# A change to a kernel

A Trainium2 kernel in Tile. Each change is traced through the code before it is run; then its result is given, and at the end why.

## The inputs

From the reference program:

~~~python
D_MODEL = 1024
BATCH = 1
SEQ = 512
DEPTH = 1
MEM_LEN = 256
POOL_WIDTH = D_MODEL // 2
POOL_WINDOWS = (2, 4, 8, 16)
POOL_GROUPS = len(POOL_WINDOWS)
POOL_GROUP_WIDTH = POOL_WIDTH // POOL_GROUPS
DIFF_HEADS = 4
DIFF_HEAD_DIM = 64
DIFF_V_DIM = 2 * DIFF_HEAD_DIM
Q_WIDTH = DIFF_HEADS * 2 * DIFF_HEAD_DIM
ATTN_WIDTH = DIFF_HEADS * DIFF_V_DIM
MIX_WIDTH = POOL_WIDTH + ATTN_WIDTH
IN_PROJ_WIDTH = POOL_WIDTH + 2 * Q_WIDTH + ATTN_WIDTH + MIX_WIDTH
Q_BLOCK = 128
ROPE_THETA = 10000.0
CROSS_HEADS = 4
CROSS_HEAD_DIM = D_MODEL // CROSS_HEADS
D_FF = 4 * D_MODEL
NORM_EPS = 1e-6
NEG_BIG = -1e30
kernel_name = "hybrid_pool_diffattn_gated_block"
_drawn_inputs = setup_inputs
def setup_inputs(seed: int = 0) -> dict:
    key = jax.random.key(seed)
    ks = jax.random.split(key, 24)
    f32 = jnp.float32
    def nrm(k, shape, scale):
        return jax.random.normal(k, shape, f32) * scale
    def gain(k, shape):
        return 1.0 + 0.02 * jax.random.normal(k, shape, f32)
    L = DEPTH
    return {
        "x": jax.random.normal(ks[0], (BATCH, SEQ, D_MODEL), f32),
        "mem": jax.random.normal(ks[1], (BATCH, MEM_LEN, D_MODEL), f32),
        "g_mix": gain(ks[2], (L, D_MODEL)),
        "w_in": nrm(ks[3], (L, D_MODEL, IN_PROJ_WIDTH), D_MODEL ** -0.5),
        "w_pool": nrm(ks[4], (L, POOL_GROUPS, POOL_GROUP_WIDTH, POOL_GROUP_WIDTH), POOL_GROUP_WIDTH ** -0.5),
        "pool_scale": gain(ks[5], (L, POOL_WIDTH)),
        "lambda_q1": nrm(ks[6], (L, DIFF_HEAD_DIM), 0.1),
        "lambda_k1": nrm(ks[7], (L, DIFF_HEAD_DIM), 0.1),
        "lambda_q2": nrm(ks[8], (L, DIFF_HEAD_DIM), 0.1),
        "lambda_k2": nrm(ks[9], (L, DIFF_HEAD_DIM), 0.1),
        "g_subln": gain(ks[10], (L, DIFF_V_DIM)),
        "w_out": nrm(ks[11], (L, MIX_WIDTH, D_MODEL), MIX_WIDTH ** -0.5),
        "g_cross": gain(ks[12], (L, D_MODEL)),
        "g_mem": gain(ks[13], (L, D_MODEL)),
        "w_cq": nrm(ks[14], (L, D_MODEL, D_MODEL), D_MODEL ** -0.5),
        "w_ckv": nrm(ks[15], (L, D_MODEL, 2 * D_MODEL), D_MODEL ** -0.5),
        "w_co": nrm(ks[16], (L, D_MODEL, D_MODEL), D_MODEL ** -0.5),
        "g_mlp": gain(ks[17], (L, D_MODEL)),
        "w_up": nrm(ks[18], (L, D_MODEL, D_FF), D_MODEL ** -0.5),
        "w_down": nrm(ks[19], (L, D_FF, D_MODEL), D_FF ** -0.5),
        "g_final": gain(ks[20], (D_MODEL,)),
    }
def setup_inputs(seed=0):
    import zlib
    import numpy as np
    out = dict(_drawn_inputs(seed))
    spreads = {}
    factors = {'g_mix': 4.334,
     'pool_scale': 8.0,
     'lambda_q1': 6.903,
     'lambda_k2': 8.0,
     'g_subln': 24.222,
     'g_cross': 8.0,
     'g_mem': 8.0,
     'g_mlp': 12.853,
     'g_final': 8.795}
    for name, (base, spread) in spreads.items():
        noise = np.random.default_rng([zlib.crc32(name.encode()), seed]).standard_normal(out[name].shape)
        drawn = base * np.exp(spread * noise) if base else spread * noise
        out[name] = jnp.asarray(drawn.astype(out[name].dtype))
    for name, factor in factors.items():
        out[name] = (out[name] * factor).astype(out[name].dtype)
    return out
~~~

## The kernel

This version passes the check below.

~~~python
import heapq
import math
from contextlib import ExitStack, nullcontext
import numpy as np
import concourse.bass as bass
import concourse.tile as tile
from concourse import mybir
from concourse._compat import with_exitstack
F32 = mybir.dt.float32
F32R = mybir.dt.float32r
AF = mybir.ActivationFunctionType
ALU = mybir.AluOpType
AX = mybir.AxisListType
P = 128
T = 512
D = 1024
KC = D // P
NT = T // P
M = 256
MT = M // P
FF = 4096
NG = FF // (P * KC)
H = 4
EPS = 1e-6
LAM_INIT = 0.8 - 0.6 * math.exp(-0.3 * 0)
WINDOWS = (2, 4, 8, 16)
PAD = 16
START, SPACE, SOFTMAX, ATTEND, FINISH, POOLING = 20, 6, 15, 3, 6, 23
MEMIN, EARLY, LATE = 16, [4, 5, 6, 0, 1], [2, 7, 3]
WARM = 8
ON_POOL = (1, 3, 5, 7), (1, 3, 5)
STAT1, STATM, TURN = 16, 20, 5
RIGHT_START, RIGHT_SPACE = 12, 10
CO_ORDER = 0, 4, 1, 5, 2, 6, 3, 7
PARTS = "A11", "A12", "A21", "A22"
ORDER = "A11", "A12", "s1", "s2", "s3", "A22", "s4"
FIRST_ORDER = "A11", "s1", "A12", "s2", "s3", "A22", "s4"
PLAN = "k0 q0 q1 k1 q2 q3 g4 k2 g5 g6 k3 g7 u0 u1 u2 u3 g0 g1 g2 g3"
G_MIX, G_CROSS, G_MEM, G_MLP, PSCALE, GSUB, LAMS = 0, 8, 16, 24, 32, 36, 37
NG_COL = LAMS
NVEC = 4 * 64
COS, SIN, MASK, RCNT = 0, 512, 1024, 1536
NCST = RCNT + 4 * PAD
@with_exitstack
def block_kernel(ctx: ExitStack, tc: tile.TileContext, x0g, xT, memT, wv, wm, wst, wcq, wdn, wckv, wpool, vecs, csts, idn, gfin, out):
    nc = tc.nc
    ctx.enter_context(tc.manual_schedule(engines={mybir.EngineType.PE}))
    pool = ctx.enter_context(tc.tile_pool(name="sb", bufs=1))
    early = ExitStack()
    apool = early.enter_context(tc.tile_pool(name="early", bufs=1))
    mid, late = {}, {}
    psum = ctx.enter_context(tc.tile_pool(name="ps", bufs=1, space=bass.MemoryType.PSUM))
    nc.scalar.add_instruction(
        mybir.InstLoadActFuncSet(
            name=nc.get_next_instruction_name(), act_func_set_id=6, ins=[], outs=[],
            engine=mybir.EngineType.Activation,
        )
    )
    uid = [0]
    def nm(s):
        uid[0] += 1
        return f"{s}_{uid[0]}"
    EARLY_TAGS = ("at", "gate", "padu", "pad", "cst")
    LATE_TAGS = ("mraw", "mhl", "sums", "few")
    MID_TAGS = ("mfac", "mraw")
    def sb(tag, shape, bufs, dt=F32):
        if tag in MID_TAGS and not late:
            return mid["pool"].tile(shape, dt, tag=tag, name=nm(tag), bufs=bufs)
        p = apool if tag in EARLY_TAGS else late["pool"] if tag in LATE_TAGS else pool
        return p.tile(shape, dt, tag=tag, name=nm(tag), bufs=bufs)
    def tmp(dt=F32):
        return sb("tmp", [P, T], 10, dt)
    def small(n=1):
        return sb("small", [P, 4], 24)[:, :n]
    def pair(tag, bufs):
        return sb(tag, [P, 2, T], bufs, F32R)
    def ps(tag, bufs):
        return psum.tile([P, T], F32, tag=tag, name=nm(tag), bufs=bufs)
    def acc():
        return ps("acc", 2)
    def f(ap):
        return ap.bitcast(F32)
    V = nc.vector
    G = nc.gpsimd
    WPOOL = ()
    ROPE_E, MERGE_E, MLO_E, ZLO_E = G, G, G, G
    S = nc.scalar
    def mm3(o, lh, ll, rh, rl, start, stop):
        nc.tensor.matmul(o, lh, rh, start=start, stop=False)
        nc.tensor.matmul(o, lh, rl, start=False, stop=False)
        nc.tensor.matmul(o, ll, rh, start=False, stop=stop)
    def split(hi, lo, src, eng=V):
        S.copy(hi, src)
        eng.tensor_tensor(lo, src, f(hi), op=ALU.subtract)
    home = sb("vx", [P, 608], 1)
    vx = home[:, :NG_COL + T]
    vec = vx[:, :NG_COL]
    cst = sb("cst", [P, NCST], 1)
    nc.sync.dma_start(vx, x0g)
    cos_r = cst[:, COS:COS + T]
    sin_r = cst[:, SIN:SIN + T]
    mask = cst[:, MASK:MASK + T]
    ident = sb("ident", [P, P], 1)
    idle = tmp(mybir.dt.bfloat16)
    V.memset(idle, 0.0)
    warm = ps("acc", 2)
    for j in range(WARM):
        nc.tensor.matmul(warm, idle[:, :P], idle, start=j == 0, stop=j == WARM - 1)
    eps = home[:, 560:561]
    V.memset(eps, EPS)
    one_f = sb("onef", [P, P], 1)
    V.memset(one_f, 1.0)
    ones = sb("ones", [P, P], 1, F32R)
    V.tensor_copy(ones, one_f)
    blocks = []
    def add(src):
        blocks.append(src)
        return len(blocks) - 1
    raw, ready = {}, {}
    def fetch(key, src, tag, bufs):
        if key not in raw:
            raw[key] = sb(tag, [P, D], bufs)
            nc.sync.dma_start(raw[key], src)
        return raw[key]
    def part(key, name):
        return (wcq if key[0] == "cq" else wst)[4 * key[1] + PARTS.index(name)]
    def load(i):
        if i >= len(blocks):
            return
        key = blocks[i]
        if isinstance(key, tuple):
            name, n = key[2], 3 if key[0] == "cq" else 5
            if name in ("s1", "s3"):
                first, then = ("A22", "A21") if name == "s1" else ("A21", "A11")
                if key not in raw:
                    r = fetch(key, part(key, first), "mraw", n)
                    nc.gpsimd.dma_start(r, part(key, then), accum_op=ALU.add)
            elif name in PARTS:
                fetch(key, part(key, name), "mraw" if name == "A11" else "wraw", n if name == "A11" else 3)
        elif i < 2 and i not in raw:
            r = raw[i] = sb("wraw", [P, D], 3)
            nc.sync.dma_start(r[:, :T], blocks[i][:, :T])
            load_x(2 * i + 1)
            nc.sync.dma_start(r[:, T:], blocks[i][:, T:])
        else:
            fetch(i, blocks[i], "wraw", 3)
    def combined(key):
        if key[2] in ("s2", "s4"):
            r = raw[key[:2] + ("s1",)]
            V.tensor_tensor(r, r, raw[key[:2] + ("A11" if key[2] == "s2" else "A12",)], op=ALU.add)
            return r
        return raw[key]
    def prep(i):
        if i >= len(blocks) or i in ready:
            return
        load(i)
        r = combined(blocks[i]) if isinstance(blocks[i], tuple) else raw[i]
        if i in SPARE:
            hi, lo = (sb("mix", [P, 2, T], 8, F32R).rearrange("p a t -> p (a t)") for _ in range(2))
        elif i >= FIRST_UP and (i - FIRST_UP + 4) % 5 > 2:
            hi = sb("mhl", [P, D], 4, F32R)
            lo = sb("mhl", [P, D], 4, F32R)
        else:
            hi = sb("whi", [P, D], 3, F32R)
            lo = sb("wlo", [P, D], 3, F32R)
        if i == 0:
            V.tensor_copy(hi[:, :T], r[:, :T])
            V.tensor_tensor(lo[:, :T], r[:, :T], f(hi[:, :T]), op=ALU.subtract)
            split(hi[:, T:], lo[:, T:], r[:, T:])
        elif i == 1:
            for c in (slice(T), slice(T, D)):
                split(hi[:, c], lo[:, c], r[:, c])
        else:
            split(hi, lo, r, G if i in WPOOL else V)
        ready[i] = (hi, lo)
    def weights(i):
        far = 4 if i >= FIRST_UP else 0
        for j in range(i, i + 4 + far):
            if j < FIRST_CQ or (mid if j < FIRST_UP else late):
                load(j)
        for j in range(i, i + 3 + far // 2):
            if j < FIRST_CQ or (mid if j < FIRST_UP else late):
                prep(j)
        return ready.pop(i)
    def rsqrt(dst, ssum, scale, v, l, by=None):
        V.tensor_scalar(v, ssum, scale, EPS, op0=ALU.mult, op1=ALU.add)
        S.activation(l, ssum, AF.Ln, bias=eps, scale=scale)
        S.activation(dst, l, AF.Exp, scale=-0.5)
        S.activation(l, dst, AF.Square)
        V.scalar_tensor_tensor(l, l, -0.5, v, op0=ALU.mult, op1=ALU.mult)
        if by is not None:
            by(dst)
        V.scalar_tensor_tensor(dst, l, 1.5, dst, op0=ALU.add, op1=ALU.mult)
    def split_sq(sq, w, eng=V):
        hi = tmp(F32R)[:, :w]
        lo = tmp(F32R)[:, :w]
        split(hi, lo, sq, eng)
        return hi, lo
    def bcast_sum(o, hi, lo):
        nc.tensor.matmul(o, ones, hi, start=True, stop=False)
        nc.tensor.matmul(o, ones, lo, start=False, stop=True)
    def rstd_full(sp, scratch, w=T):
        o = ps("tr", 2)[:, :w]
        bcast_sum(o, *sp)
        r = sb("rstd", [P, w], 1) if w == T else sb("mrstd", [P, w + 48], 1)[:, :w]
        rsqrt(r, o, 1.0 / D, scratch, tmp()[:, :w])
        return r
    def rstd_rows(sp, n):
        hi, lo = sp
        o = ps("tr", 2)
        for i in range(n):
            c = slice(i * P, (i + 1) * P)
            nc.tensor.matmul(o[:, 2 * i:2 * i + 2], hi[:, c], ones[:, :2], start=True, stop=False)
            nc.tensor.matmul(o[:, 2 * i:2 * i + 2], lo[:, c], ones[:, :2], start=False, stop=True)
        r = sb("rrow", [P, 16], 2)[:, :2 * n]
        rsqrt(r, o[:, :2 * n], 1.0 / D, sb("rscr", [P, 8], 4)[:, :2 * n], sb("rscr", [P, 8], 4)[:, :2 * n])
        return r
    def accumulate(ss, k, src, w=T):
        if k == 0:
            S.activation(ss, src, AF.Square)
        else:
            sq = tmp()[:, :w]
            S.activation(sq, src, AF.Square)
            V.tensor_tensor(ss, ss, sq, op=ALU.add)
    def scaled(hi, lo, src, g):
        S.activation(hi, src, AF.Copy, scale=g)
        V.scalar_tensor_tensor(lo, src, g, f(hi), op0=ALU.mult, op1=ALU.subtract)
    clock = [0]
    due = []
    def after(steps, fn, *args):
        heapq.heappush(due, (clock[0] + steps, uid[0], fn, args))
        uid[0] += 1
    def run_due():
        while due and due[0][0] <= clock[0]:
            _, _, fn, args = heapq.heappop(due)
            fn(*args)
    def tick(n=1):
        for _ in range(n):
            clock[0] += 1
            run_due()
    def flush():
        while due:
            clock[0] = max(clock[0], due[0][0])
            run_due()
    def tile_mm(o, w, rhs, ks=range(KC), first=True, last=True):
        ks = list(ks)
        for n, k in enumerate(ks):
            c = slice(k * P, (k + 1) * P)
            mm3(o, w[0][:, c], w[1][:, c], rhs[k][0], rhs[k][1],
                first and n == 0, last and n == len(ks) - 1)
            tick()
    WU, WQ, WK, WGATE, WOUT, WCO = 0, 4, 8, 12, 20, 28
    base = {"u": WU, "q": WQ, "k": WK, "g": WGATE}
    plan = [(e[0], int(e[1])) for e in
            PLAN.split()]
    where = {}
    for k in range(4):
        where["v", k] = add(wv[k])
    for kind, m in plan:
        where[kind, m] = add(wm[base[kind] + m])
    for m in range(KC):
        where["out", m] = add(wm[WOUT + m])
    for m in range(KC):
        where["mk", m] = add(wckv[m])
    for half in range(2):
        for k in range(4):
            where["mv", half, k] = add(wckv[KC + 4 * half + k])
    FIRST_CQ = len(blocks)
    for n in range(2):
        for name in ORDER:
            where["cq", n, name] = add(("cq", n, name))
    for m in CO_ORDER:
        where["co", m] = add(wm[WCO + m])
    FIRST_UP = len(blocks)
    for g in range(NG):
        for n in (2 * g, 2 * g + 1):
            for name in FIRST_ORDER if n == 0 else ORDER:
                where["up", n, name] = add(("up", n, name))
        for m in range(KC):
            where["dn", g, m] = add(wdn[KC * g + m])
    SPARE = [where["dn", NG - 1, m] for m in (4, 6, 7)]
    def W(*key):
        return weights(where[key])
    xr = {0: vx[:, NG_COL:]}
    xg = {}
    ss = sb("ss", [P, T], 1)
    st = {}
    def load_x(k):
        xr[k] = tmp()
        nc.sync.dma_start(xr[k], xT[:, k, :])
    def x_in(k):
        pr = pair("xg", 8)
        scaled(pr[:, 0, :], pr[:, 1, :], xr[k], vec[:, G_MIX + k:G_MIX + k + 1])
        xg[k] = (pr[:, 0, :], pr[:, 1, :])
    load(0)
    x_in(0)
    prep(0)
    x_in(1)
    load_x(2)
    load(1)
    for k in range(4, KC):
        load_x(k)
        if k % 2:
            load(k // 2)
    nc.sync.dma_start(cst, csts)
    nc.sync.dma_start(ident, idn)
    def lambdas():
        lvec = tmp()[:, :NVEC]
        nc.gpsimd.dma_start(lvec, vecs)
        few = sb("lam", [P, 16], 1)
        lam, lsum, gsub = few[:, :4], few[:, 4:8], few[:, 8:9]
        for j in range(2):
            b = 128 * j
            V.tensor_tensor(lvec[:, b:b + 64], lvec[:, b:b + 64], lvec[:, b + 64:b + 128], op=ALU.mult)
            V.tensor_reduce(lsum[:, j:j + 1], lvec[:, b:b + 64], axis=AX.X, op=ALU.add)
            S.activation(lam[:, j:j + 1], lsum[:, j:j + 1], AF.Exp)
        V.tensor_tensor(lam[:, 2:3], lam[:, 0:1], lam[:, 1:2], op=ALU.subtract)
        V.tensor_scalar(lam[:, 3:4], lam[:, 2:3], LAM_INIT, None, op0=ALU.add)
        V.tensor_scalar(gsub, vec[:, GSUB:GSUB + 1], 1.0 - LAM_INIT, None, op0=ALU.mult)
        st["lam"], st["gsub"] = lam[:, 3:4], gsub
    def v_proj():
        o = [ps("sc", 3), ps("sc", 3), ps("sc", 3), ps("av", 1)]
        tbs = [slice(i * P, (i + 1) * P) for i in range(NT)]
        for b in range(4):
            wh, wl = W("v", b)
            for kk in range(2):
                k = 2 * b + kk
                if k not in xg:
                    x_in(k)
                c = slice(kk * T, (kk + 1) * T)
                for i, tb in enumerate(tbs):
                    nc.tensor.matmul(o[i], xg[k][0][:, tb], wh[:, c], start=k == 0, stop=False)
                for i, tb in enumerate(tbs):
                    nc.tensor.matmul(o[i], xg[k][1][:, tb], wh[:, c], start=False, stop=False)
                for i, tb in enumerate(tbs):
                    nc.tensor.matmul(o[i], xg[k][0][:, tb], wl[:, c], start=False, stop=k == KC - 1)
                accumulate(ss, k, xr[k])
        sp = split_sq(ss, T)
        def stats():
            r = rstd_full(sp, ss)
            st["rstd"] = r
            rr = rstd_rows(sp, NT)
            V.tensor_tensor(cos_r, cos_r, r, op=ALU.mult)
            V.tensor_tensor(sin_r, sin_r, r, op=ALU.mult)
            vs = []
            for i in range(NT):
                vh = sb("vr", [P, T], 8, F32R)
                vl = sb("vr", [P, T], 8, F32R)
                scaled(vh, vl, o[i], rr[:, 2 * i:2 * i + 1])
                vs.append((vh, vl))
            st["v"] = vs
            lambdas()
        after(3, stats)
    def qk_proj(which, h):
        o = acc()
        tile_mm(o, W(which, h), xg)
        a, b = tmp(), tmp()
        for j in range(4):
            S.copy(b[32 * (j ^ 1):32 * (j ^ 1) + 32, :], o[32 * j:32 * j + 32, :])
        V.tensor_tensor(a, o, cos_r, op=ALU.mult)
        ROPE_E.tensor_tensor(b, b, sin_r, op=ALU.mult)
        nc.gpsimd.tensor_tensor(a, a, b, op=ALU.add)
        s = pair("s", 6)
        top, bot = slice(0, 64), slice(64, 128)
        S.copy(s[top, 0, :], a[top, :])
        V.tensor_tensor(s[bot, 0, :], a[top, :], f(s[top, 0, :]), op=ALU.subtract)
        S.copy(s[bot, 1, :], a[bot, :])
        V.tensor_tensor(s[top, 1, :], a[bot, :], f(s[bot, 1, :]), op=ALU.subtract)
        st[which, h] = s
        if which == "k":
            z = pair("s", 6)
            nc.sync.dma_start(f(z[top, :, :]), f(s[bot, :, :]))
            nc.sync.dma_start(f(z[bot, :, :]), f(s[top, :, :]))
            st["z", h] = z
    def scores(h, i):
        q, k, z = st["q", h], st["k", h], st["z", h]
        n = P * (i + 1)
        tb = slice(i * P, (i + 1) * P)
        es, sm = [], small(2)
        for c in range(2):
            o = ps("sc", 3)
            nc.tensor.matmul(o[:, :n], q[:, c, tb], k[:, c, :n], start=True, stop=False)
            nc.tensor.matmul(o[:, :n], q[:, c, tb], z[:, c, :n], start=False, stop=True)
            e, mn = tmp(), small()
            with tc.high_priority():
                V.tensor_tensor_reduce(e[:, :n], o[:, :n], mask[:, T - n:], -0.125, 3.0e38,
                                       ALU.add, ALU.min, mn)
                S.activation(e[:, :n], e[:, :n], AF.Exp, bias=mn, scale=-1.0, accum_out=sm[:, c:c + 1])
            es.append(e)
        V.reciprocal(sm, sm)
        V.tensor_tensor(sm[:, 1:2], sm[:, 1:2], st["lam"], op=ALU.mult)
        S.activation(es[1][:, :n], es[1][:, :n], AF.Copy, scale=sm[:, 1:2])
        V.scalar_tensor_tensor(es[0][:, :n], es[0][:, :n], sm[:, 0:1], es[1][:, :n],
                               op0=ALU.mult, op1=ALU.subtract)
        after(SOFTMAX, flip, h, i, es[0])
    def flip(h, i, a):
        if i == 0:
            st["at", h] = (sb("at", [P, NT, T], 2, F32R), sb("at", [P, NT, T], 2, F32R))
        at = st["at", h]
        n = P * (i + 1)
        tr = ps("tr", 2)
        for b in range(i + 1):
            nc.tensor.transpose(tr[:, b * P:(b + 1) * P], a[:, b * P:(b + 1) * P], ident)
        src = tr[:, :n].rearrange("p (b t) -> p b t", t=P)
        split(at[0][:, :i + 1, i * P:(i + 1) * P], at[1][:, :i + 1, i * P:(i + 1) * P], src)
        if i == NT - 1:
            after(ATTEND, attend, h)
    def attend(h):
        at = st["at", h]
        o = ps("av", 1)
        e = slice(h * P, (h + 1) * P)
        for b in range(NT):
            vh, vl = st["v"][b]
            mm3(o[:, b * P:], vh[:, e], vl[:, e], at[0][:, b, b * P:], at[1][:, b, b * P:],
                b == 0, b == NT - 1)
        sq = tmp()
        S.activation(sq, o, AF.Square)
        sp = split_sq(sq, T)
        def finish():
            s = ps("tr", 2)
            bcast_sum(s, *sp)
            y = tmp()
            rsqrt(y, s, 1.0 / P, sq, tmp(),
                  lambda r: V.scalar_tensor_tensor(r, o, st["gsub"], r, op0=ALU.mult, op1=ALU.mult))
            merge(4 + h, y)
        after(FINISH, finish)
    gate, mixed, pooled = {}, {}, {}
    def gate_proj(m):
        o = acc()
        tile_mm(o, W("g", m), xg)
        g = sb("gate", [P, T], 3)
        V.tensor_tensor(g, o, st["rstd"], op=ALU.mult)
        t = tmp()
        S.activation(t, g, AF.Abs)
        S.activation(t, t, AF.Exp, scale=-1.0)
        S.activation(t, t, AF.Ln, bias=one_f[:, 0:1])
        V.scalar_tensor_tensor(g, g, 0.0, t, op0=ALU.min, op1=ALU.subtract)
        S.activation(g, g, AF.Exp)
        gate[m] = g
        if m in pooled:
            merge(m, pooled[m])
    def merge(m, y):
        eng = MERGE_E if m < 4 else V
        eng.tensor_tensor(y, y, gate.pop(m), op=ALU.mult)
        pr = pair("mix", 8)
        split(pr[:, 0, :], pr[:, 1, :], y, MLO_E if m < 4 else V)
        mixed[m] = (pr[:, 0, :], pr[:, 1, :])
    def pool_weights():
        r = sb("wraw", [P, D], 3)[:, :T]
        nc.sync.dma_start(r, wpool)
        p = pair("s", 6)
        split(p[:, 0, :], p[:, 1, :], r)
        st["wp"] = p
    def u_proj(g):
        if g == 0:
            pool_weights()
        w = WINDOWS[g]
        o = acc()
        tile_mm(o, W("u", g), xg)
        u = sb("padu", [P, PAD + T], 2)
        V.memset(u[:, :PAD], 0.0)
        V.tensor_tensor(u[:, PAD:], o, st["rstd"], op=ALU.mult)
        cur, step = u, 1
        while step < w:
            nxt = sb("pad", [P, PAD + T], 2)
            V.memset(nxt[:, :PAD], 0.0)
            nc.gpsimd.tensor_tensor(nxt[:, PAD:], cur[:, PAD:], cur[:, PAD - step:PAD + T - step], op=ALU.add)
            cur, step = nxt, 2 * step
        z = tmp()
        V.scalar_tensor_tensor(z[:, PAD:], cur[:, 2 * PAD:], 1.0 / w, u[:, 2 * PAD:],
                               op0=ALU.mult, op1=ALU.subtract)
        V.tensor_tensor(z[:, :PAD], cur[:, PAD:2 * PAD], cst[:, RCNT + PAD * g:RCNT + PAD * (g + 1)], op=ALU.mult)
        V.tensor_tensor(z[:, :PAD], z[:, :PAD], u[:, PAD:2 * PAD], op=ALU.subtract)
        sp = split_sq(z, T, ZLO_E)
        after(POOLING, pool_mix, g, sp)
    def pool_mix(g, sp):
        y = ps("tr", 2)
        c = slice(g * P, (g + 1) * P)
        mm3(y, st["wp"][:, 0, c], st["wp"][:, 1, c], sp[0], sp[1], True, True)
        if g % 2 == 0:
            st["pooled"] = sb("s", [P, 2, T], 6)
        t = st["pooled"][:, g % 2, :]
        S.activation(t, y, AF.Copy, scale=vec[:, PSCALE + g:PSCALE + g + 1])
        pooled[g] = t
        if g in gate:
            merge(g, t)
    v_proj()
    tiles = {"q": lambda m: qk_proj("q", m), "k": lambda m: qk_proj("k", m), "g": gate_proj, "u": u_proj}
    for n, (kind, m) in enumerate(plan):
        if n == 2:
            for j in range(H * NT):
                after(START + SPACE * j, scores, j // NT, j % NT)
        tiles[kind](m)
    res = {}
    def residual(m, o):
        t = res[m]
        V.tensor_tensor(t, o, t, op=ALU.add)
    def projection(key, rhs, early, late, done, between=None, order=range(KC)):
        held = []
        for m in order[:3]:
            w = W(key, m)
            o = ps("sc", 3)
            tile_mm(o, w, rhs, early, True, False)
            held.append((o, w))
        if between:
            between()
        for m, (o, w) in zip(order, held):
            tile_mm(o, w, rhs, late, False, True)
            done(m, o)
        for m in order[3:]:
            o = acc()
            tile_mm(o, W(key, m), rhs, early + late)
            done(m, o)
    def mem_in():
        mg = {}
        sm = sb("ssm", [P, M], 1)
        for k2 in range(KC // 2):
            t = st["mem"][k2 // 2][:, k2 % 2 * T:(k2 % 2 + 1) * T]
            pr = pair("s", 6)
            for kk in range(2):
                k = 2 * k2 + kk
                c = slice(kk * M, (kk + 1) * M)
                scaled(pr[:, 0, c], pr[:, 1, c], t[:, c], vec[:, G_MEM + k:G_MEM + k + 1])
                accumulate(sm, k, t[:, c], M)
                mg[k] = (pr[:, 0, c], pr[:, 1, c])
        st["mg"] = mg
        sp = split_sq(sm, M)
        def stats():
            st["mrstd"] = rstd_full(sp, sm, M)
            st["mrow"] = rstd_rows(sp, MT)
        after(STATM, stats)
    def mem_k(m):
        o = acc()[:, :M]
        tile_mm(o, W("mk", m), st["mg"])
        t = tmp()[:, :M]
        V.tensor_tensor(t, o, st["mrstd"], op=ALU.mult)
        if m % 2 == 0:
            st["mkp"] = pair("mix", 8)
        p, c = st["mkp"], slice((m % 2) * M, (m % 2 + 1) * M)
        split(p[:, 0, c], p[:, 1, c], t)
        st["mk", m] = (p[:, 0, c], p[:, 1, c])
    def mem_v(half):
        o = [acc(), acc()] if half else [ps("sc", 3), ps("sc", 3)]
        for b in range(4):
            wh, wl = W("mv", half, b)
            for kk in range(2):
                k = 2 * b + kk
                c = slice(kk * T, (kk + 1) * T)
                for i in range(MT):
                    tb = slice(i * P, (i + 1) * P)
                    mm3(o[i], st["mg"][k][0][:, tb], st["mg"][k][1][:, tb], wh[:, c], wl[:, c],
                        k == 0, k == KC - 1)
                    tick()
        for i in range(MT):
            p = pair("mix", 8)
            scaled(p[:, 0, :], p[:, 1, :], o[i], st["mrow"][:, 2 * i:2 * i + 1])
            st["mv", half, i] = (p[:, 0, :], p[:, 1, :])
    A, B = slice(0, M), slice(M, T)
    class Right(dict):
        def __init__(self, col, tag, bufs, tag2, bufs2):
            super().__init__((n, {}) for n in ("B11", "T1", "B21", "B22", "T2", "T3", "T4"))
            self.col, self.pair, self.pair2 = col, (tag, bufs), (tag2, bufs2)
            self.kept, self.half, self.rest = {}, None, []
        def parts(self, name, k, pr, c):
            self[name][k] = (pr[:, 0, c], pr[:, 1, c])
        def gain(self, m):
            return vec[:, self.col + m:self.col + m + 1]
        def add(self, m):
            k, t, g = m % 4, res[m], self.gain(m)
            x = tmp()
            pr = pair(*self.pair)
            if m < 4:
                S.activation(x, t, AF.Copy, scale=g)
                V.tensor_tensor(x[:, B], x[:, A], x[:, B], op=ALU.subtract)
                self.kept[k] = x[:, B]
                split(pr[:, 0, :], pr[:, 1, :], x)
                self.parts("B11", k, pr, A)
                self.parts("T1", k, pr, B)
                return
            S.activation(x, t, AF.Copy, scale=g)
            b12 = tmp()[:, :M]
            S.activation(b12, res[k][:, B], AF.Copy, scale=self.gain(k))
            y = tmp()
            V.scalar_tensor_tensor(y[:, A], x[:, B], -1.0, self.kept[k], op0=ALU.mult, op1=ALU.subtract)
            V.tensor_tensor(y[:, B], x[:, B], b12, op=ALU.subtract)
            p2 = pair(*self.pair2)
            split(p2[:, 0, :], p2[:, 1, :], y)
            self.parts("T2", k, p2, A)
            self.parts("T3", k, p2, B)
            self.parts("B21", k, pr, A)
            self.parts("B22", k, pr, B)
            if m < KC - 1:
                self.finish(k, x, y, pr)
            else:
                self.rest.append((k, x, y, pr))
        def finish(self, k, x, y, pr):
            split(pr[:, 0, :], pr[:, 1, :], x)
            V.scalar_tensor_tensor(y[:, A], y[:, A], -1.0, x[:, A], op0=ALU.mult, op1=ALU.subtract)
            if k % 2 == 0:
                self.half = pair(*self.pair2)
            c = slice(k % 2 * M, k % 2 * M + M)
            split(self.half[:, 0, c], self.half[:, 1, c], y[:, A])
            self.parts("T4", k, self.half, c)
        def last(self):
            for r in self.rest:
                self.finish(*r)
    ss1 = sb("ss", [P, T], 1)
    rcross = Right(G_CROSS, "xg", 8, "mfac", 6)
    def done_out(m, o):
        residual(m, o)
        accumulate(ss1, m, res[m])
    middle = ExitStack()
    def settle():
        flush()
        early.close()
        mid["pool"] = middle.enter_context(tc.tile_pool(name="mid", bufs=1))
        for m in range(KC):
            res[m] = sb("vr", [P, T], 8)
            nc.sync.dma_start(res[m], xT[:, m, :])
        st["mem"] = [sb("mraw", [P, D], 3) for _ in range(2)]
        for j, t in enumerate(st["mem"]):
            nc.sync.dma_start(t, memT[:, 4 * j:4 * j + 4, :])
        after(MEMIN, mem_in)
    projection("out", mixed, EARLY, LATE, done_out, settle)
    sp1 = split_sq(ss1, T)
    def stats1():
        r = rstd_rows(sp1, NT)
        st["r1"] = [r[:, 2 * i:2 * i + 1] for i in range(NT)]
        V.tensor_scalar(r, r, 1.0 / 16.0, None, op0=ALU.mult)
    after(STAT1, stats1)
    cross_o = {}
    def cross_scores(h, tag, bufs):
        es = []
        for j in range(NT // 2):
            o = ps(tag, bufs)
            for b in range(2):
                i = 2 * j + b
                tb = slice(i * P, (i + 1) * P)
                for c in range(2):
                    q, k = st["cq", 2 * h + c], st["mk", 2 * h + c]
                    mm3(o[:, b * M:(b + 1) * M], q[0][:, tb], q[1][:, tb], k[0], k[1], c == 0, c == 1)
            mx, sm = small(2), small(2)
            V.tensor_reduce(mx, o.rearrange("p (b m) -> p b m", b=2), axis=AX.X, op=ALU.max, negate=True)
            e = tmp()
            for b in range(2):
                c, r = slice(b * M, (b + 1) * M), st["r1"][2 * j + b]
                V.tensor_tensor(mx[:, b:b + 1], mx[:, b:b + 1], r, op=ALU.mult)
                S.activation(e[:, c], o[:, c], AF.Exp, bias=mx[:, b:b + 1], scale=r, accum_out=sm[:, b:b + 1])
            V.reciprocal(sm, sm)
            for b in range(2):
                c = slice(b * M, (b + 1) * M)
                V.tensor_scalar(e[:, c], e[:, c], sm[:, b:b + 1], None, op0=ALU.mult)
            es.append(e)
        st["p", h] = es
    def cross_transpose(h):
        pt = pair("mfac", 6), pair("mfac", 6)
        for j, e in enumerate(st["p", h]):
            tr = ps("tr", 2)
            for c in range(MT):
                for b in range(2):
                    nc.tensor.transpose(tr[:, (2 * c + b) * P:(2 * c + b + 1) * P],
                                        e[:, b * M + c * P:b * M + (c + 1) * P], ident)
            src = tr.rearrange("p (c t) -> p c t", c=MT)
            split(pt[0][:, :, j * M:(j + 1) * M], pt[1][:, :, j * M:(j + 1) * M], src)
        st["pt", h] = pt
    def cross_out(h):
        pt = st["pt", h]
        for dc in range(2):
            o = ps("av", 1) if (h, dc) in ((0, 0), (3, 1)) else acc()
            m = 2 * h + dc
            c = slice((m % 4) * P, (m % 4) * P + P)
            for i in range(MT):
                vh, vl = st["mv", m // 4, i]
                mm3(o, vh[:, c], vl[:, c], pt[0][:, i, :], pt[1][:, i, :], i == 0, i == MT - 1)
            pr = pair("xg", 8)
            split(pr[:, 0, :], pr[:, 1, :], o)
            cross_o[m] = (pr[:, 0, :], pr[:, 1, :])
    for m in range(KC):
        after(RIGHT_START + RIGHT_SPACE * m, rcross.add, m)
    after(RIGHT_START + RIGHT_SPACE * KC, rcross.last)
    for m in range(KC):
        mem_k(m)
    mem_v(0)
    mem_v(1)
    def seven(key, n, order, factors, finish):
        u, five = {}, None
        def plus(new, o, old):
            if new not in u:
                u[new] = tmp()
            V.tensor_tensor(u[new], o, u[old], op=ALU.add)
        for name in order:
            o = ps("sc", 3)
            block_product(W(key, n, name), factors[RIGHT[name]], o)
            if name == "A11":
                u["P1"] = tmp()
                S.copy(u["P1"], o)
            elif name == "s2":
                plus("U2", o, "P1")
            elif name == "s1":
                five = o
            elif name == "s3":
                plus("U3", o, "U2")
                plus("C22", five, "U3")
                u["U4"] = u["U2"]
                plus("U4", five, "U2")
                finish("22", u["C22"], -1.0)
            elif name == "A12":
                plus("C11", o, "P1")
                finish("11", u["C11"], 1.0)
            elif name == "A22":
                u["C21"] = u["U3"]
                plus("C21", o, "U3")
                finish("21", u["C21"], -1.0)
            elif name == "s4":
                u["C12"] = u["U4"]
                plus("C12", o, "U4")
                finish("12", u["C12"], 1.0)
    def two(t):
        return t.rearrange("p (j t) -> p j t", j=2)
    RIGHT = {"A11": "B11", "s2": "T2", "s1": "T1", "s3": "T3", "A12": "B21", "A22": "T4", "s4": "B22"}
    def block_product(w, rhs, o):
        for i in range(2):
            for k in range(4):
                e = slice((4 * i + k) * P, (4 * i + k + 1) * P)
                mm3(o[:, i * M:(i + 1) * M], w[0][:, e], w[1][:, e], *rhs[k], k == 0, k == 3)
                if k % 2:
                    tick()
    def quads(tag, bufs, store, j0):
        x, y = ((pair(tag, bufs), pair(tag, bufs)) for _ in range(2))
        for i in range(2):
            store(j0 + i, (x[0][:, i, :], x[1][:, i, :]))
            store(j0 + 2 + i, (y[0][:, i, :], y[1][:, i, :]))
        return {c: (q[0][:, :, h], q[1][:, :, h])
                for c, q, h in (("11", x, A), ("12", x, B), ("21", y, A), ("22", y, B))}
    def cross_query(n):
        def store(m, p):
            st["cq", m] = p
        q = quads("s", 6, store, 4 * n)
        def finish(c, t, sign):
            hi, lo = q[c]
            t = two(t)
            if sign > 0:
                split(hi, lo, t)
            else:
                S.activation(hi, t, AF.Copy, scale=sign)
                V.scalar_tensor_tensor(lo, t, sign, f(hi), op0=ALU.mult, op1=ALU.subtract)
        seven("cq", n, ORDER, rcross, finish)
    cross_query(0)
    after(2, cross_scores, 1, "acc", 2)
    after(7, cross_scores, 0, "acc", 2)
    after(23, cross_transpose, 1)
    after(26, cross_transpose, 0)
    cross_query(1)
    flush()
    cross_scores(3, "sc", 3)
    cross_out(1)
    cross_scores(2, "sc", 3)
    cross_transpose(3)
    cross_out(0)
    cross_out(3)
    after(2, cross_transpose, 2)
    after(7, cross_out, 2)
    right = Right(G_MLP, "mix", 8, "s", 6)
    def done_co(m, o):
        with tc.high_priority() if m in CO_ORDER[-2:] else nullcontext():
            residual(m, o)
            right.add(m)
        if m == KC - 1:
            right.last()
    def renew():
        flush()
        middle.close()
        late["pool"] = ctx.enter_context(tc.tile_pool(name="late", bufs=1))
    projection("co", cross_o, [0, 1, 2, 3, 6, 7], [4, 5], done_co, renew, CO_ORDER)
    sums = sb("sums", [P, 24], 1)
    rows = {}
    def square_sum(t, i, col):
        S.activation(tmp(), rows[t, i], AF.Square, accum_out=sums[:, col:col + 1])
    def turn(i, t):
        o = ps("tr", 2) if t % 2 else acc()
        for j in range(4):
            nc.tensor.transpose(o[:, j * P:(j + 1) * P], res[4 * i + j][:, t * P:(t + 1) * P], ident)
        rows[t, i] = sb("vr", [P, T], 8)
        S.copy(rows[t, i], o)
        square_sum(t, i, NT * i + t)
        if i and t == NT - 1:
            v = sums[:, :NT]
            V.tensor_tensor(v, v, sums[:, NT:2 * NT], op=ALU.add)
            V.tensor_scalar(v, v, 1.0 / D, EPS, op0=ALU.mult, op1=ALU.add)
            V.reciprocal(sums[:, 2 * NT:3 * NT], v)
    for i in range(2):
        for t in range(NT):
            after(TURN + NT * i + t, turn, i, t)
    def gather(t, i, o):
        y = rows[t, i]
        V.scalar_tensor_tensor(y, o, sums[:, 2 * NT + t:2 * NT + t + 1], y, op0=ALU.mult, op1=ALU.add)
    gf = []
    def norm(t):
        few = sb("few", [P, 8], 4)
        x, v, l, r = (few[:, j:j + 1] for j in range(4))
        c = 3 * NT + 2 * t
        V.tensor_tensor(x, sums[:, c:c + 1], sums[:, c + 1:c + 2], op=ALU.add)
        V.tensor_scalar(v, x, 1.0 / D, EPS, op0=ALU.mult, op1=ALU.add)
        S.activation(l, v, AF.Ln)
        S.activation(r, l, AF.Exp, scale=-0.5)
        V.tensor_tensor(l, r, r, op=ALU.mult)
        V.scalar_tensor_tensor(l, l, -0.5, v, op0=ALU.mult, op1=ALU.mult)
        V.scalar_tensor_tensor(r, l, 1.5, r, op0=ALU.add, op1=ALU.mult)
        for i in range(2):
            y = rows[t, i]
            if i:
                V.scalar_tensor_tensor(y, y, r, gf[0][:, T:], op0=ALU.mult, op1=ALU.mult)
            else:
                S.activation(y, y, AF.Copy, scale=r)
            queue = nc.scalar if t == NT - 1 and i == 0 else nc.sync
            queue.dma_start(out[t * P:(t + 1) * P, i * T:(i + 1) * T], y)
    def up_set(n, act, j0):
        q = quads("xg", 8, act.__setitem__, j0)
        def finish(c, t, sign):
            hi, lo = q[c]
            t = two(t)
            S.activation(t, t, AF.Relu, scale=sign)
            S.activation(t, t, AF.Square)
            split(hi, lo, t)
        seven("up", n, FIRST_ORDER if n == 0 else ORDER, right, finish)
    def down_part(o, t, act, ks, wt, first, last):
        for kk, k in enumerate(ks):
            e, c = slice(kk * T, (kk + 1) * T), slice(t * P, (t + 1) * P)
            mm3(o, act[k][0][:, c], act[k][1][:, c], wt[0][:, e], wt[1][:, e], first and kk == 0, last and kk == 1)
            tick()
    def down(g, act):
        for i in range(2):
            ws = []
            for h in range(2):
                o = [ps("tr", 2) if h else acc() for _ in range(2)]
                for b in range(4):
                    if not h:
                        ws.append(W("dn", g, 4 * i + b))
                    for t in range(2):
                        down_part(o[t], 2 * h + t, act, (2 * b, 2 * b + 1), ws[b], b == 0, b == 3)
                for t in range(2):
                    gather(2 * h + t, i, o[t])
    def last_down(g, act):
        gf.append(sb("mraw", [P, D], 5))
        nc.sync.dma_start(gf[0], gfin)
        ws = {}
        for h in range(2):
            for i in range(2):
                o = [ps("tr", 2) if i else acc() for _ in range(2)]
                steps = [(b, t) for b in range(4) for t in range(2)]
                if h and i:
                    steps = [(b, t) for t in range(2) for b in range(4)]
                for b, t in steps:
                    if (i, b) not in ws:
                        ws[i, b] = W("dn", g, 4 * i + b)
                    down_part(o[t], 2 * h + t, act, (2 * b, 2 * b + 1), ws[i, b], b == 0, b == 3)
                    if b == 3:
                        r = 2 * h + t
                        with tc.high_priority():
                            gather(r, i, o[t])
                            square_sum(r, i, 3 * NT + 2 * r + i)
                            if i:
                                norm(r)
                            else:
                                V.tensor_tensor(rows[r, 0], rows[r, 0], gf[0][:, :T], op=ALU.mult)
    for g in range(NG):
        act = {}
        for n in (2 * g, 2 * g + 1):
            up_set(n, act, 4 * (n % 2))
        (last_down if g == NG - 1 else down)(g, act)
    flush()
def _mtiles(w):
    k, n = w.shape
    return w.reshape(k // P, P, n // P, P).transpose(2, 1, 0, 3).reshape(n // P, P, k)
def _ntiles(w):
    k, n = w.shape
    return (w.reshape(k // (2 * P), 2, P, n // T, T).transpose(3, 0, 2, 1, 4)
            .reshape(-1, P, 2 * T))
def _constants():
    c = np.zeros((P, NCST), np.float32)
    e = -np.arange(0, 64, 2, dtype=np.float32) / np.float32(64)
    inv = (10000.0 ** e.astype(np.float64)).astype(np.float32)
    ang = np.arange(T, dtype=np.float32)[:, None] * inv[None, :]
    cos, sin = np.cos(ang).T, np.sin(ang).T
    for j in range(4):
        c[32 * j:32 * j + 32, COS:COS + T] = cos
        c[32 * j:32 * j + 32, SIN:SIN + T] = sin if j % 2 else -sin
    q, k = np.arange(P)[:, None], np.arange(P)[None, :]
    c[:, MASK + T - P:MASK + T] = np.where(k > q, np.float32(-1e30), np.float32(0))
    for g, w in enumerate(WINDOWS):
        cnt = np.minimum(np.arange(PAD) + 1, w).astype(np.float32)
        c[:, RCNT + PAD * g:RCNT + PAD * (g + 1)] = np.float32(1) / cnt
    return c
def _layout(i):
    w_in = i["w_in"][0]
    col = lambda a: a.reshape(-1, P).T
    wm = np.concatenate(
        [_mtiles(w_in[:, :1536]), _mtiles(w_in[:, 2048:]), _mtiles(i["w_out"][0]),
         _mtiles(i["w_co"][0])])
    wst = (i["w_up"][0].reshape(2, 4, P, NG, 2, 2, 2, P).transpose(3, 4, 5, 0, 2, 6, 1, 7)
           .reshape(NG * 8, P, D))
    wcq = (i["w_cq"][0].reshape(2, 4, P, 2, 2, 2, P).transpose(3, 4, 0, 2, 5, 1, 6)
           .reshape(8, P, D))
    wdn = (i["w_down"][0].reshape(NG, 4, 2, P, 2, T).transpose(0, 4, 1, 3, 2, 5)
           .reshape(NG * KC, P, D))
    wckv = np.concatenate([_mtiles(i["w_ckv"][0][:, :D]), _ntiles(i["w_ckv"][0][:, D:])])
    lams = np.concatenate([i[n][0] for n in ("lambda_q1", "lambda_k1", "lambda_q2", "lambda_k2")])
    xT = i["x"][0].reshape(T, KC, P).transpose(2, 1, 0)
    gains = [col(i[n]) for n in ("g_mix", "g_cross", "g_mem", "g_mlp", "pool_scale", "g_subln")]
    return {
        "x0g": np.concatenate(gains + [xT[:, 0, :]], axis=1),
        "xT": xT,
        "memT": i["mem"][0].reshape(M, KC, P).transpose(2, 1, 0),
        "wv": _ntiles(w_in[:, 1536:2048]),
        "wm": wm,
        "wst": wst,
        "wcq": wcq,
        "wdn": wdn,
        "wckv": wckv,
        "wpool": i["w_pool"][0].transpose(1, 0, 2).reshape(P, T),
        "vecs": np.broadcast_to(lams, (P, NVEC)),
        "csts": _constants(),
        "idn": np.eye(P, dtype=np.float32),
        "gfin": np.broadcast_to(i["g_final"], (P, D)),
    }
def kernel(**inputs):
    import concourse.bacc as bacc
    from concourse.bass_utils import run_bass_kernel_spmd
    arrays = {n: np.ascontiguousarray(a) for n, a in
              _layout({k: np.asarray(v) for k, v in inputs.items()}).items()}
    nc = bacc.Bacc("TRN2", target_bir_lowering=False, num_devices=1)
    args = [nc.dram_tensor(n, a.shape, mybir.dt.from_np(a.dtype), kind="ExternalInput").ap()
            for n, a in arrays.items()]
    args.append(nc.dram_tensor("out", (T, D), F32, kind="ExternalOutput").ap())
    with tile.TileContext(nc, schedule_with_timeline_sim=True) as tc:
        block_kernel(tc, *args)
    r = run_bass_kernel_spmd(nc, [arrays], core_ids=[0])
    return np.ascontiguousarray(r.results[0]["out"].reshape(1, T, D))
~~~

## The check

Each version is built for the chip and then run in the instruction-level simulator with its race detector on. The run must end, and the outputs must be finite and agree with the reference within bounds. A version can fail by a data race, a semaphore race, a deadlock, NaN or inf, wrong values, a read of memory that it has not written, or a refusal by the build. The simulator fills memory that was never written with NaN and refuses most reads of bytes that still belong to an earlier tile. Tile gives a tile its slot at its first write; tiles of one tag take their slots in the order in which the code first writes them, while other ready work may be reordered; a deadlock over slots is found when the kernel is built.

## Change 1, to the kernel above

~~~diff
--- before.py
+++ after.py
@@ -34,6 +34,8 @@
 CO_ORDER = 0, 4, 1, 5, 2, 6, 3, 7
 PARTS = "A11", "A12", "A21", "A22"
 ORDER = "A11", "A12", "s1", "s2", "s3", "A22", "s4"
+CHAIN_ORDER = "A11", "s3", "s2", "A12", "s1", "A22", "s4"
+CHAIN_LIST = "A11", "s3", "s1", "s2", "A12", "A22", "s4"
 FIRST_ORDER = "A11", "s1", "A12", "s2", "s3", "A22", "s4"
 PLAN = "k0 q0 q1 k1 q2 q3 g4 k2 g5 g6 k3 g7 u0 u1 u2 u3 g0 g1 g2 g3"
 G_MIX, G_CROSS, G_MEM, G_MLP, PSCALE, GSUB, LAMS = 0, 8, 16, 24, 32, 36, 37
@@ -85,10 +87,10 @@
     WPOOL = ()
     ROPE_E, MERGE_E, MLO_E, ZLO_E = G, G, G, G
     S = nc.scalar
-    def mm3(o, lh, ll, rh, rl, start, stop):
-        nc.tensor.matmul(o, lh, rh, start=start, stop=False)
-        nc.tensor.matmul(o, lh, rl, start=False, stop=False)
-        nc.tensor.matmul(o, ll, rh, start=False, stop=stop)
+    def mm3(o, lh, ll, rh, rl, start, stop, free=False):
+        nc.tensor.matmul(o, lh, rh, start=start, stop=False, skip_group_check=free)
+        nc.tensor.matmul(o, lh, rl, start=False, stop=False, skip_group_check=free)
+        nc.tensor.matmul(o, ll, rh, start=False, stop=stop, skip_group_check=free)
     def split(hi, lo, src, eng=V):
         S.copy(hi, src)
         eng.tensor_tensor(lo, src, f(hi), op=ALU.subtract)
@@ -178,7 +180,7 @@
         for j in range(i, i + 4 + far):
             if j < FIRST_CQ or (mid if j < FIRST_UP else late):
                 load(j)
-        for j in range(i, i + 3 + far // 2):
+        for j in range(i, i + 3 + far // 4):
             if j < FIRST_CQ or (mid if j < FIRST_UP else late):
                 prep(j)
         return ready.pop(i)
@@ -274,7 +276,7 @@
     FIRST_UP = len(blocks)
     for g in range(NG):
         for n in (2 * g, 2 * g + 1):
-            for name in FIRST_ORDER if n == 0 else ORDER:
+            for name in FIRST_ORDER if n == 0 else CHAIN_LIST:
                 where["up", n, name] = add(("up", n, name))
         for m in range(KC):
             where["dn", g, m] = add(wdn[KC * g + m])
@@ -682,14 +684,14 @@
         mem_k(m)
     mem_v(0)
     mem_v(1)
-    def seven(key, n, order, factors, finish):
+    def seven(key, n, order, factors, finish, bank={}):
         u, five = {}, None
         def plus(new, o, old):
             if new not in u:
                 u[new] = tmp()
             V.tensor_tensor(u[new], o, u[old], op=ALU.add)
         for name in order:
-            o = ps("sc", 3)
+            o = bank.get(name) or ps("sc", 3)
             block_product(W(key, n, name), factors[RIGHT[name]], o)
             if name == "A11":
                 u["P1"] = tmp()
@@ -715,14 +717,16 @@
                 u["C12"] = u["U4"]
                 plus("C12", o, "U4")
                 finish("12", u["C12"], 1.0)
+    own = []
     def two(t):
         return t.rearrange("p (j t) -> p j t", j=2)
     RIGHT = {"A11": "B11", "s2": "T2", "s1": "T1", "s3": "T3", "A12": "B21", "A22": "T4", "s4": "B22"}
-    def block_product(w, rhs, o):
+    def block_product(w, rhs, o, onto=False):
         for i in range(2):
             for k in range(4):
                 e = slice((4 * i + k) * P, (4 * i + k + 1) * P)
-                mm3(o[:, i * M:(i + 1) * M], w[0][:, e], w[1][:, e], *rhs[k], k == 0, k == 3)
+                mm3(o[:, i * M:(i + 1) * M], w[0][:, e], w[1][:, e], *rhs[k],
+                    not onto and i == 0 and k == 0, i == 1 and k == 3, True)
                 if k % 2:
                     tick()
     def quads(tag, bufs, store, j0):
@@ -772,12 +776,13 @@
         middle.close()
         late["pool"] = ctx.enter_context(tc.tile_pool(name="late", bufs=1))
     projection("co", cross_o, [0, 1, 2, 3, 6, 7], [4, 5], done_co, renew, CO_ORDER)
+    own.extend(acc() for _ in range(2))
     sums = sb("sums", [P, 24], 1)
     rows = {}
     def square_sum(t, i, col):
         S.activation(tmp(), rows[t, i], AF.Square, accum_out=sums[:, col:col + 1])
     def turn(i, t):
-        o = ps("tr", 2) if t % 2 else acc()
+        o = ps("tr", 2)
         for j in range(4):
             nc.tensor.transpose(o[:, j * P:(j + 1) * P], res[4 * i + j][:, t * P:(t + 1) * P], ident)
         rows[t, i] = sb("vr", [P, T], 8)
@@ -814,15 +819,40 @@
                 S.activation(y, y, AF.Copy, scale=r)
             queue = nc.scalar if t == NT - 1 and i == 0 else nc.sync
             queue.dma_start(out[t * P:(t + 1) * P, i * T:(i + 1) * T], y)
+    def chained(key, n, factors, finish):
+        x, y, w = ps("sc", 3), own[n % 2], ps("sc", 3)
+        u, seven = tmp(), tmp()
+        for name in CHAIN_ORDER:
+            o = x if name in ("A11", "A12") else w if name in ("s3", "A22") else y
+            block_product(W(key, n, name), factors[RIGHT[name]], o, name in ("s2", "A12", "s1", "A22", "s4"))
+            if name == "A11":
+                S.copy(y, x)
+            elif name == "s3":
+                S.copy(seven, w)
+            elif name == "s2":
+                S.copy(u, y)
+            elif name == "A12":
+                finish("11", x, 1.0)
+            elif name == "s1":
+                V.tensor_tensor(seven, y, seven, op=ALU.add)
+                finish("22", seven, -1.0)
+            elif name == "A22":
+                V.tensor_tensor(u, w, u, op=ALU.add)
+                finish("21", u, -1.0)
+            elif name == "s4":
+                finish("12", y, 1.0)
     def up_set(n, act, j0):
         q = quads("xg", 8, act.__setitem__, j0)
         def finish(c, t, sign):
             hi, lo = q[c]
-            t = two(t)
-            S.activation(t, t, AF.Relu, scale=sign)
-            S.activation(t, t, AF.Square)
-            split(hi, lo, t)
-        seven("up", n, FIRST_ORDER if n == 0 else ORDER, right, finish)
+            r = two(tmp())
+            S.activation(r, two(t), AF.Relu, scale=sign)
+            S.activation(r, r, AF.Square)
+            split(hi, lo, r)
+        if n:
+            chained("up", n, right, finish)
+        else:
+            seven("up", n, FIRST_ORDER, right, finish, {"A11": own[1], "s2": own[0]})
     def down_part(o, t, act, ks, wt, first, last):
         for kk, k in enumerate(ks):
             e, c = slice(kk * T, (kk + 1) * T), slice(t * P, (t + 1) * P)
@@ -832,7 +862,7 @@
         for i in range(2):
             ws = []
             for h in range(2):
-                o = [ps("tr", 2) if h else acc() for _ in range(2)]
+                o = [ps("tr", 2) if h else ps("sc", 3) for _ in range(2)]
                 for b in range(4):
                     if not h:
                         ws.append(W("dn", g, 4 * i + b))
@@ -846,7 +876,7 @@
         ws = {}
         for h in range(2):
             for i in range(2):
-                o = [ps("tr", 2) if i else acc() for _ in range(2)]
+                o = [ps("tr", 2) if i else ps("sc", 3) for _ in range(2)]
                 steps = [(b, t) for b in range(4) for t in range(2)]
                 if h and i:
                     steps = [(b, t) for t in range(2) for b in range(4)]
~~~

### Trace

1. Hunks in order.
 - Adds `CHAIN_ORDER` (use order) and `CHAIN_LIST` (load order).
 - `mm3` gains `free`, passed as `skip_group_check`.
 - `weights` prepares `far // 4` = 1 further block instead of 2.
 - The `up` blocks for n > 0 are listed by `CHAIN_LIST`.
 - `seven` takes a `bank` map; `own` is an empty list.
 - `block_product` starts only at i == 0, k == 0, or never with `onto`, and stops only at i == 1, k == 3.
 - `own` takes both `acc` banks after the `co` projection.
 - `turn` uses only tag `tr`.
 - `chained` is new: x and w in `sc`, y in `own[n % 2]`, u and seven in `tmp`.
 - `up_set` writes ReLU output to a fresh `tmp`.
 - `down` and `last_down` take `sc` where they took `acc`.

2. Does the chain compute the same four quarters? Old: U2 = P1 + s2T2, U3 = U2 + s3T3, C22 = U3 + s1T1, U4 = U2 + s1T1, C11 = P1 + A12B21, C21 = U3 + A22T4, C12 = U4 + s4B22. New: y gets P1 by `S.copy(y, x)`; `seven` = s3T3; y becomes U2 and is copied to u; x becomes C11; y becomes U4; `seven` = U4 + s3T3 = C22. Then w = s3T3 + A22T4, u = w + U2 = C21, and y = C12. The signs 1, -1, -1, 1 match. The algebra closes.

3. Does a matmul with start False add onto x and w? A11 starts x: the first matmul clears the bits of the whole 2 KiB bank and writes columns 0:256. At i = 1, k = 0 there is no start, the bits for 256:512 are clear, so it overwrites and sets them. A later block adds in all 512 columns. The PSUM page of the Trainium skill states both halves: clear per bank and quadrant, overwrite where the bit is clear. The `cross_query` blocks take the same path in fresh `sc` tiles and start each one.

4. Does it add onto y, seeded by ScalarE? The same page warns that an engine write never sets a bit and that a nonzero seed is lost where the bit is clear. So who sets them? n = 0 runs `seven(..., {"A11": own[1], "s2": own[0]})`, with `onto` False, so both banks are cleared once and all 512 columns on 128 partitions are set. From n = 1 (own[1]), n = 2 (own[0]) to n = 7 (own[1]), y is never started again. Does any other tile use those banks? After `own.extend`, `turn` uses `tr`, and `down` and `last_down` use `sc` and `tr`; no `acc()` remains. The bits stay set and the seeds survive.

5. PSUM slots: acc 2 + sc 3 + tr 2 + av 1 = 8 banks. `own[1]` is written before `own[0]`; with two slots and two tiles, that reversal blocks nothing once the last `co` accumulators are read. `chained` holds two of three `sc` slots; `down` holds two at h = 0, each released by `gather`. In n = 0, s1 waits in `sc` until s3 while A12 and s3 take the other two (s2 is in own[0]). It fits.

6. Load order against use order. Local positions: A11 0, s3 1, s1 2, s2 3, A12 4, A22 5, s4 6. Use goes 0, 1, 3, 4, 2, 5, 6. `weights(0)` prepares 0..3, `weights(1)` adds 4, `weights(3)` adds 5 and 6 and pops 3, `weights(4)` adds 7 and pops 4. `weights(2)` then covers 2..5: 3 and 4 are no longer in `ready`, so `prep(3)` and `prep(4)` run again. Is that harmful? `combined` for s2 executes `V.tensor_tensor(r, r, raw[... "A11"], op=ALU.add)` a second time, spoiling the raw s1 tile.

7. Who reads raw s1 afterwards? Only s2 and s4. s1 was split in `prep(2)` before the first s2, and s4 in `prep(6)` during `weights(3)`, earlier than the repeat. Their hi and lo tiles are separate. The repeated results go into `ready[3]` and `ready[4]`, which nobody pops. The next set uses other keys. Values are intact; the repeat only costs time and lengthens lifetimes.

8. Do the longer lifetimes block slots? `mraw` (5): before the repeat of an even set, A11, s3, s1, A11', s3', s1' are loaded; s3's slot is free after its prep, so six tiles fit. `wraw` (3), even set: 4, 5 and 11 are loaded before 4 is re-read, so three fit. Odd set: 11 is held until its repeat in `weights(9)`; 12 and 14 take the others; 15 follows prep 12 and 16 follows prep 14. 17 waits for a slot, but nothing before the repeat needs 17: the preps ahead of it reach only 14. No cycle.

9. Split tiles: s1 is held while s2 and A12 are used. When all three lie in `whi`, they are three tiles for three slots; when s1 and s2 lie in `mhl`, two pairs fit four slots. The unread repeats release at their write. They come after block 14 or earlier in write order, whose data is present, so the tensor queue keeps moving.

10. The last set, n = 7: its lookahead reaches `dn` blocks 14..18 in load, and preps up to 14 before the repeat. `SPARE` blocks (m = 4, 6, 7) are prepared from `weights(15)` on, after `right` has been read for the last time. The `mix` slots are free by then.

11. Order of accesses on y: `S.copy(u, y)` reads before s1 writes; `V.tensor_tensor(seven, y, seven...)` reads before s4 writes; `finish("12", y, 1.0)` reads before the copy at n + 2. All are accesses to one tile, which Tile orders with semaphores, per bank. The tensor engine is held in written order.

12. Operand rules: each VectorE add has one PSUM input (y or w) and one SBUF input; ScalarE writes y as fp32, which PSUM permits; GpSimd touches none of them. `two(t)` on a PSUM tile only rearranges. The new r is written by ReLU before Square reads it, and `xg` pairs are first written in the old order 11, 22. `tmp` carries u, seven and an r or two, well under ten. The local name `seven` in `chained` hides the function only there.

13. In `turn`, `tick` may place transposes between matmuls of an open group; they go to `tr` banks, so no bits of x, y or w change. `rows` is complete by tick 12, before the first `gather`.

14. Weighing: no fault follows to a failure. The riskiest access is the matmul onto a ScalarE-seeded y, closed by the n = 0 map `{"A11": own[1], "s2": own[0]}`. Next is the repeated s2 preparation, closed by `prep(6)` running in `weights(3)`. What stays open is whether the builder accepts `skip_group_check` and a tile as a truth value in `bank.get(name) or ps("sc", 3)`; nothing printed speaks against either. The forecast is a pass.

Verdict before the run: it passes the check (chance of passing: 84 in 100).

### Result

The version deadlocked.

~~~text
DeadlockException: Deadlock detected!
Tile mraw_966_4556 (needed by I-4557, InstDMACopy from kernel.py::125) is waiting for a slot of tag 'mraw' of pool 'late' (bufs=5); all of that tag's slots are held by mraw_831_3839, mraw_862_3937, mraw_869_3975, mraw_885_4043, mraw_963_4538.
Tile vr_873_3993 (needed by I-3994, InstTensorCopy from kernel.py::789) is waiting for a slot of tag 'vr' of pool 'sb' (bufs=8); all of that tag's slots are held by vr_461_1893, vr_462_1895, vr_463_1897, vr_464_1899, vr_465_1901, vr_466_1903, vr_467_1905, vr_468_1907.
Tile whi_902_4121 (needed by I-4123, InstTensorCopy from kernel.py::95) is waiting for a slot of tag 'whi' of pool 'sb' (bufs=3); all of that tag's slots are held by whi_838_3880, whi_863_3939, whi_865_3944.
Tile mhl_918_4230 (needed by I-4232, InstTensorCopy from kernel.py::95) is waiting for a slot of tag 'mhl' of pool 'late' (bufs=4); all of that tag's slots are held by mhl_870_3978, mhl_871_3979, mhl_886_4046, mhl_887_4047.
Tile tr_878_4018 (needed by I-4019, InstMatmult from kernel.py::787) is waiting for a slot of tag 'tr' of pool 'ps' (bufs=2); all of that tag's slots are held by tr_872_3988, tr_875_4003.
Tile wraw_932_4304 (needed by I-4305, InstDMACopy from kernel.py::125) is waiting for a slot of tag 'wraw' of pool 'sb' (bufs=3); all of that tag's slots are held by wraw_906_4152, wraw_913_4193, wraw_929_4272.
If the tiles on a line above must be live at the same time, raise bufs= for their tag or give some of them another tag.
  line 965, in kernel: with tile.TileContext(nc, schedule_with_timeline_sim=True) as tc:
~~~

## Trying a fix

The `vr` line is the root. `vr_873` is the first `rows` tile, and the eight holders `vr_461` to `vr_468` are the eight `res` tiles. A row tile copied by `S.copy(rows[t, i], o)` gets a slot only when `res[0]` to `res[3]` end, and all four turns of i = 0 read them. Turns 0 and 1 fill `tr_872` and `tr_875`; turn 2 needs `tr_878`, so turn 3 never runs. The change's `o = ps("tr", 2)` set this off: two tags gave four banks before. The `whi`, `mhl`, `wraw` and `mraw` lines likely follow from the stopped tensor queue. For i = 1 the four row tiles and `res[4]` to `res[7]` fill `vr` again. Four banks are needed outside `own`: idle `av`, two `tr` and the third `sc` supply them without touching the seeded banks.

~~~diff
--- before.py
+++ after.py
@@ -783,5 +783,5 @@
         S.activation(tmp(), rows[t, i], AF.Square, accum_out=sums[:, col:col + 1])
     def turn(i, t):
-        o = ps("tr", 2)
+        o = ps("tr", 2) if t % 2 else ps("sc", 3) if t else ps("av", 1)
         for j in range(4):
             nc.tensor.transpose(o[:, j * P:(j + 1) * P], res[4 * i + j][:, t * P:(t + 1) * P], ident)
~~~

All four transposed tiles of one i now fit at once, so turn 3 frees four `res` slots before any row copy must finish. During the turns `sc` holds s1, A12 and one turned tile, exactly three; the earlier turned tile leaves before turn(1, 2) needs its slot. `av` has no later user. The repeated preparations form no cycle in a recount, but they and the seeded accumulation were hidden behind this deadlock and remain the risk. Chance of passing: 82 in 100.

The patched version passed the check.

The run confirms that the deadlock is gone and that no second fault met the check: the repeated preparations and the seeded accumulation ran with it, though not on a chip. The patch cures the fault and keeps `own`. It keeps `turn` off the `acc` banks: odd t stays in `tr`, as before the change, and even t, which the change had moved to `tr`, now takes `av` or `sc`. Blocks 3 and 4 of each chained set are still prepared twice; `prep`, which tests `i in ready`, is the place to mend.

## Why change 1 failed

The rule that decides the case comes from the check's text and the message: a tile takes its slot at its first write and holds it until its accesses end. With the destination tag full of sources, every turned tile has to stay in PSUM until a source has had its last read. Before the change, `o = ps("tr", 2) if t % 2 else acc()` protected these lines with two banks of each tag. The tensor engine is under `manual_schedule`, so later matmuls could not pass the blocked transpose.

On a chip. The build stops while the instructions are being ordered, so no program exists and nothing reaches a chip.

The trace in hindsight. Step 13 went wrong, with step 5 before it. Step 13 asked only whether the transposes disturb the bits of x, y or w and took `rows` to be "complete by tick 12", as if calling `turn` on a tick meant that its copy can run. Step 5 summed eight banks and said "It fits" without counting how many `tr` tiles must be live together. The printed lines settle it: `res[m] = sb("vr", [P, T], 8)` and `rows[t, i] = sb("vr", [P, T], 8)` share one tag.

Steps 6 and 7 hold: `i in ready` lets blocks 3 and 4 be prepared again, and the values survive. The conclusion of step 8, "No cycle", is borne out by the patched version, which passes with the repeats in place.

To carry over. When a change takes banks from a stage that moves data between tiles of one full tag, count how many staging tiles must be filled before the first source is read for the last time and frees a slot, and compare that count with the banks left.
